# A change to a kernel

A Trainium2 kernel in Tile. Each change is traced through the code before it is run; then its result is given, and at the end why.

## The inputs

From the reference program:

~~~python
D_MODEL = 1024
BATCH = 1
SEQ = 1024
DEPTH = 2
N_A_LAYERS = DEPTH // 2
N_B_LAYERS = DEPTH - N_A_LAYERS
SSM_WIDTH = D_MODEL
GROUP = 16
N_GROUPS = SSM_WIDTH // GROUP
STATE = 64
DT_MIN = 1e-3
DT_MAX = 1e-1
N_HEADS = 16
HEAD_DIM = D_MODEL // N_HEADS
ATTN_WIDTH = N_HEADS * HEAD_DIM
Q_BLOCK = 128
EPS = 1e-6
kernel_name = "yoco_s5_fox_adaln_hybrid"
_drawn_inputs = setup_inputs
def setup_inputs(seed: int = 0) -> dict:
    key = jax.random.key(seed)
    ks = iter(jax.random.split(key, 40))
    f32 = jnp.float32
    def nrm(shape, scale):
        return scale * jax.random.normal(next(ks), shape, f32)
    D, E, G, P, NA, NB = D_MODEL, SSM_WIDTH, N_GROUPS, STATE, N_A_LAYERS, N_B_LAYERS
    AW, H = ATTN_WIDTH, N_HEADS
    inp = {}
    inp['x'] = nrm((BATCH, SEQ, D), 1.0)
    inp['c'] = nrm((BATCH, D), 1.0)
    inp['a_norm_g'] = 1.0 + nrm((NA, D), 0.02)
    inp['a_mod_w'] = nrm((NA, D, 3 * D), 0.5 * D ** -0.5)
    inp['a_mod_b'] = nrm((NA, 3 * D), 0.02)
    inp['a_w_in'] = nrm((NA, D, 2 * E), D ** -0.5)
    inp['a_log_dt'] = jax.random.uniform(next(ks), (NA, G), f32, math.log(DT_MIN), math.log(DT_MAX))
    inp['a_A_re'] = -0.5 + nrm((NA, G, P), 0.01)
    inp['a_A_im'] = math.pi * jnp.broadcast_to(jnp.arange(P, dtype=f32), (NA, G, P)) + nrm((NA, G, P), 0.01)
    inp['a_B_re'] = nrm((NA, G, P, GROUP), (2 * GROUP) ** -0.5)
    inp['a_B_im'] = nrm((NA, G, P, GROUP), (2 * GROUP) ** -0.5)
    inp['a_C_re'] = nrm((NA, G, GROUP, P), 0.5)
    inp['a_C_im'] = nrm((NA, G, GROUP, P), 0.5)
    inp['a_D'] = nrm((NA, E), 1.0)
    inp['a_w_glu'] = nrm((NA, E, E), E ** -0.5)
    inp['a_b_glu'] = nrm((NA, E), 0.02)
    inp['a_w_out'] = nrm((NA, E, D), E ** -0.5)
    inp['kv_norm_g'] = 1.0 + nrm((D,), 0.02)
    inp['kv_mod_w'] = nrm((D, 2 * D), 0.5 * D ** -0.5)
    inp['kv_mod_b'] = nrm((2 * D,), 0.02)
    inp['kv_w'] = nrm((D, 2 * AW + H), D ** -0.5)
    inp['kv_f_bias'] = jax.random.uniform(next(ks), (H,), f32, 1.0, 4.0)
    inp['k_norm_g'] = 1.0 + nrm((HEAD_DIM,), 0.02)
    inp['b_norm_g'] = 1.0 + nrm((NB, D), 0.02)
    inp['b_mod_w'] = nrm((NB, D, 3 * D), 0.5 * D ** -0.5)
    inp['b_mod_b'] = nrm((NB, 3 * D), 0.02)
    inp['b_w_in'] = nrm((NB, D, 2 * AW), D ** -0.5)
    inp['q_norm_g'] = 1.0 + nrm((NB, HEAD_DIM), 0.02)
    inp['b_w_out'] = nrm((NB, AW, D), AW ** -0.5)
    return inp
def setup_inputs(seed=0):
    import zlib
    import numpy as np
    out = dict(_drawn_inputs(seed))
    spreads = {}
    factors = {'a_norm_g': 8.0,
     'a_mod_b': 7.971,
     'a_A_re': 8.0,
     'a_b_glu': 8.0,
     'kv_norm_g': 8.0,
     'kv_mod_b': 8.0,
     'k_norm_g': 8.0,
     'b_norm_g': 8.0,
     'b_mod_b': 7.332,
     'q_norm_g': 8.0}
    for name, (base, spread) in spreads.items():
        noise = np.random.default_rng([zlib.crc32(name.encode()), seed]).standard_normal(out[name].shape)
        drawn = base * np.exp(spread * noise) if base else spread * noise
        out[name] = jnp.asarray(drawn.astype(out[name].dtype))
    for name, factor in factors.items():
        out[name] = (out[name] * factor).astype(out[name].dtype)
    return out
~~~

## The kernel

This version passes the check below. Parts that the changes do not touch are left out, as marked.

~~~python
import itertools
import math
from contextlib import ExitStack
import numpy as np
import concourse.bass as bass
import concourse.tile as tile
from concourse import mybir
from concourse.bass_utils import run_bass_kernel_spmd
from concourse.masks import make_identity
F32 = mybir.dt.float32
F32R = mybir.dt.float32r
BF16 = mybir.dt.bfloat16
AF = mybir.ActivationFunctionType
ALU = mybir.AluOpType
PSUM = bass.MemoryType.PSUM
DRAM = bass.MemoryType.DRAM
P = 128
D = 1024
KT = D // P
L = 1024
NG = 64
GC = 16
NS = 64
TC = 8
NCH = L // TC
NH = 16
HD = 64
HL = L // 2
EPS = 1e-6
BIG = 1e30
# ... lines 31 to 37 stand in the diff
           (4, 0), (5, 0), (6, 0), (7, 0), (6, 1), (7, 1), (4, 1), (5, 1))
PI_LO = 3.1415925
def trunk(tc, a, out):
    nc = tc.nc
    V, S, G, T, Q = nc.vector, nc.scalar, nc.gpsimd, nc.tensor, nc.sync
    top = ExitStack()
    with top:
        cst = top.enter_context(tc.tile_pool(name="cst", bufs=1))
        wpool = top.enter_context(tc.tile_pool(name="wpool", bufs=2))
        apool = top.enter_context(tc.tile_pool(name="apool", bufs=1))
        dram = top.enter_context(tc.tile_pool(name="dram", bufs=1, space=DRAM))
        pj = top.enter_context(tc.tile_pool(name="pj", bufs=2, space=PSUM))
        modx = ExitStack()
        modp = modx.enter_context(tc.tile_pool(name="modp", bufs=2, side="right"))
        def ctile(shape, nm, dt=F32):
            return cst.tile(shape, dt, name=nm, tag=nm)
# ... lines 54 to 56 left out
        G.memset(onesm, 1.0 / D)
        eps_t = ctile([P, 1], "eps_t")
        G.memset(eps_t, EPS)
        one_t = ctile([P, 1], "one_t")
        G.memset(one_t, 1.0)
        vecs = ctile([P, 98], "vecs")
        c_b = modp.tile([P, D], F32, name="c_b", tag="c_b", bufs=1)
        Q.dma_start(out=c_b, in_=a["c"].broadcast_to([P, D]))
        Q.dma_start(out=vecs, in_=a["vecs"])
        vec, at0 = {}, 0
        for nm, w in (("a_g", 8), ("kv_g", 8), ("b_g", 8), ("b_glu", 8), ("kg", 1), ("qg", 1), ("modb", 64)):
# ... lines 68 to 73 stand in the diff
            hi = wpool.tile(shape, F32R, name="w_hi", tag="w_hi")
            lo = wpool.tile(shape, F32R, name="w_lo", tag="w_lo")
            split(raw, hi, lo, None, l_eng)
# ... lines 77 to 99 stand in the diff
            ps = [pj.tile([P, HL], F32, name=f"pj_{nm}{i}", tag="pj") for i in range(2)]
            for ks in (range(KT - 1), range(KT - 1, KT)):
                for i in range(2):
                    project_part(ps[i], w, act, i, ks)
            return ps
        S.activation(c_b, c_b, AF.Silu)
        mod = ctile([P, 64], "mod")
        def gemv(mw, n):
# ... lines 108 to 116 stand in the diff
                mod_held.append((n, mw))
                mod_next[0] += 1
        def mod_take(behind, keep=0):
            while len(mod_held) > keep:
                n, mw = mod_held.pop(0)
                with tc.issue_after(behind):
                    gemv(mw, n)
        def mod_bias(lo, hi, nm):
            t = ctile([P, hi - lo], nm)
            V.tensor_tensor(out=t, in0=mod[:, lo:hi], in1=vec["modb"][:, lo:hi], op=ALU.add)
            return t
        def mod_scale(lo, hi, g, nm):
            t = mod_bias(lo, hi, nm)
            V.scalar_tensor_tensor(out=t, in0=t, scalar=1.0, in1=g, op0=ALU.add, op1=ALU.mult)
            V.tensor_scalar(out=t, in0=t, scalar1=-0.5, scalar2=None, op0=ALU.mult)
            return t
        def neg2_rsqrt(v, r, ps, o):
            S.activation(v, ps, AF.Identity, bias=eps_t)
            S.activation(r, v, AF.Ln)
            S.activation(r, r, AF.Exp, scale=-0.5)
            V.tensor_tensor(out=v, in0=v, in1=r, op=ALU.mult)
            V.tensor_tensor(out=v, in0=v, in1=r, op=ALU.mult)
            V.scalar_tensor_tensor(out=o, in0=v, scalar=-3.0, in1=r, op0=ALU.add, op1=ALU.mult)
        def modulated(x, k, i, s, sh, act, pool=None, l_eng=None):
            sl = slice(HL * i, HL * i + HL)
            h = pool.tile([P, HL], F32, name="hmod", tag="hmod", bufs=2) if pool else x[k][:, sl]
            S.activation(act[0][k][i], x[k][:, sl], AF.Identity, scale=s[:, k:k + 1], bias=sh[:, k:k + 1])
            V.tensor_scalar(out=h, in0=x[k][:, sl], scalar1=s[:, k:k + 1], scalar2=sh[:, k:k + 1], op0=ALU.mult, op1=ALU.add)
            (l_eng or V).tensor_tensor(out=act[1][k][i], in0=h, in1=act[0][k][i].bitcast(F32), op=ALU.subtract)
# ... lines 146 to 148 left out
        def y_rows(e):
            return y_d[e].rearrange("(i c) (g k) -> (c g) i k", c=GC, k=NCH)
        l0 = ExitStack()
        with l0:
            s5 = l0.enter_context(tc.tile_pool(name="s5", bufs=1, reuse_waits="tile"))
            x0x = ExitStack()
            xp = x0x.enter_context(tc.tile_pool(name="xp", bufs=1, reuse_waits="tile"))
            pj0 = x0x.enter_context(tc.tile_pool(name="pj0", bufs=1, space=PSUM, reuse_waits="tile"))
            tmp = x0x.enter_context(tc.tile_pool(name="s5tmp", bufs=1, reuse_waits="tile"))
# ... lines 158 to 164 left out
            def tt(o, x, y, op, eng=V):
                return eng.tensor_tensor(out=o, in0=x, in1=y, op=op).ins
            def mul(o, x, y, eng=V):
                return tt(o, x, y, ALU.mult, eng)
            def halves(nm, top_v, bot_v):
                t = (tmp if nm[0] == "s" else s5).tile([P, 1], F32, name=nm, tag=nm)
                G.memset(t[0:64], top_v)
                G.memset(t[64:128], bot_v)
# ... lines 173 to 180 left out
            G.memset(ebase, e32)
            def exp_exact(o, y, t, base):
                G.tensor_tensor(out=o, in0=base, in1=y, op=ALU.pow)
                V.tensor_scalar(out=t, in0=y, scalar1=ecorr, scalar2=1.0, op0=ALU.mult, op1=ALU.add)
# ... lines 185 to 189 left out
            V.tensor_scalar(out=ddt, in0=ident[0:NG, 0:NG], scalar1=dt1, scalar2=None, op0=ALU.mult)
            onest = tmp.tile([NG, P], F32, name="onest")
            G.memset(onest, 1.0)
            dps = pj0.tile([P, NG], F32, name="dps", tag="dps")
            T.matmul(dps[:, 0:NG], onest, ddt, start=True, stop=True)
# ... lines 195 to 202 left out
            q2 = q2x = modp.tile([P, L], F32, name="q2x", tag="q2x", bufs=1)
# ... lines 204 to 206 left out
            s_a, sc1, ga = (ctile([P, 8], nm) for nm in ("s_a", "sc1", "ga"))
            V.tensor_scalar(out=sc1, in0=vec["modb"][:, 8:16], scalar1=1.0, scalar2=None, op0=ALU.add)
            V.tensor_scalar(out=ga, in0=vec["a_g"], scalar1=-0.5, scalar2=None, op0=ALU.mult)
            u01 = [[pj0.tile([P, HL], F32, name=f"u{e}_{c}", tag=f"u{e}_{c}") for c in range(2)] for e in range(2)]
# ... lines 211 to 216 left out
            TOK = (0, 512, 768)
# ... lines 218 to 227 left out
            mps = [pj.tile([P, HL], F32, name=f"msx{i}", tag="pj") for i in range(2)]
            for k in range(KT):
# ... lines 230 to 236 left out
                for i in range(2):
                    hi, xs = act[0][k][i][:, 0:HL], xt[:, HL * i:HL * i + HL]
# ... lines 239 to 249 left out
            raw2 = wpool.tile([P, KT, P], F32, name="w_raw", tag="w_raw", bufs=1)
# ... lines 251 to 253 left out
            for k in range(KT):
                last_mod = mod_tile(k)
                hi, b = act[0][k][1][:, HL:], vec["modb"][:, k:k + 1]
# ... lines 257 to 263 left out
            for i in range(2):
                sl = slice(HL * i, HL * i + HL)
                neg2_rsqrt(vx[:, sl], q2[:, sl], mps[i], q2[:, sl])
            def chunk(w, c, nm):
                ps = pj.tile([P, HL], F32, name=f"{nm}_{c}", tag="pj")
# ... lines 269 to 276 left out
            def u_strip(e, w=None, done=(), ets=()):
# ... lines 278 to 280 left out
                for c in (2, 0, 1):
# ... lines 282 to 289 left out
                    n, k0 = width(c), TOK[c] // TC
# ... lines 291 to 295 left out
            def z_strip(e):
                w = weight_strip(a["a_w_in"][8 + e], [P, KT, P], l_eng=V)
                ez = [s5.tile([P, TC, 64], F32, name=f"ez{i}", tag="et", bufs=3) for i in range(2)]
                for c in (2, 0, 1):
# ... lines 300 to 302 left out
                    n, i, k0 = width(c), TOK[c] // HL, TOK[c] % HL // TC
# ... lines 304 to 422 left out
            s5ps = l0.enter_context(tc.tile_pool(name="s5ps", bufs=1, space=PSUM, reuse_waits="tile"))
            sbm = l0.enter_context(tc.tile_pool(name="sbm", bufs=2, reuse_waits="tile"))
            sb = l0.enter_context(tc.tile_pool(name="sb", bufs=2, reuse_waits="tile"))
# ... lines 426 to 434 left out
            def tables(e, st):
# ... lines 436 to 441 left out
                end = tt(sT, sT, cT, ALU.subtract)
# ... lines 443 to 470 left out
            def turn_in(hb, st):
                ps = s5ps.tile([P, 4, P], F32, name="pin", tag="pin", bufs=1)
                for g in range(4):
                    end = T.transpose(out=ps[:, g, :], in_=st["wm"][:, g].rearrange("p c j -> p (c j)"), identity=ident).ins
# ... lines 475 to 487 left out
            def toeplitz(e, st):
                pk = st["pk"]
                kev = sbm.tile([GC, 8, 8, GC], F32, name="kev", tag="kev", bufs=1)
                for q in range(4):
                    S.activation(kev[:, q:8:4].rearrange("c h m d -> c h (m d)"), pk[32 * q:32 * q + GC], AF.Copy)
                mi = minb[e % 2]
                for j in range(8):
                    Q.dma_start(out=mi[j:P:8, :, j:8, :], in_=kev[:, :, 0:8 - j, :])
            def load_u(e, st):
                st["uu"] = sb.tile([P, 8, NCH], F32, name="uu", tag="uu")
                loaded.append(Q.dma_start(out=st["uu"], in_=u_d[P * e:P * e + P].rearrange("(g c) j k -> (c j) g k", c=GC)).ins)
            def states_in(e, st):
                v1, v2 = big("v1"), big("v2")
                st["v"] = v1, v2
                for hb in range(2):
                    vp_ = s5ps.tile([P, 4, P], F32, name="vps", tag="vps", bufs=2)
                    for g in range(4):
                        end = T.matmul(vp_[:, g, :], st["min"][:, 4 * hb + g, :], st["uu"][:, 4 * hb + g, :], start=True, stop=True).ins
                    S.activation(v1[:, 4 * hb:4 * hb + 4], vp_, AF.Copy)
                swap_halves(v2, v1)
                return end
            def scan(e, st):
                (v1, v2), (cT, sT) = st.pop("v"), st["tab"]
                n1 = NCH - 1
                S.activation(dT[:, :, 1:], dec[:, 8 * e:8 * e + 8].unsqueeze(2).broadcast_to([P, 8, n1]), AF.Copy)
                r1 = st["r1"] = big("r1")
                G.memset(r1[:, :, 0:1], 0.0)
                mul(r1[:, :, 1:], cT[:, :, 1:], v1[:, :, 0:n1])
                mul(v2[:, :, 0:n1], sT[:, :, 1:], v2[:, :, 0:n1])
                tt(r1[:, :, 1:], r1[:, :, 1:], v2[:, :, 0:n1], ALU.add)
                r2, r3 = st["r"] = big("v1"), big("v2")
                end = V.tensor_tensor_scan(out=r2.rearrange("p g k -> p (g k)"), data0=dT.rearrange("p g k -> p (g k)"),
                                           data1=r1.rearrange("p g k -> p (g k)"), initial=0.0, op0=ALU.mult, op1=ALU.add).ins
                swap_halves(r3, r2, Q)
                return end
            def rotate_back(st):
# ... lines 524 to 526 left out
                return tt(r1, r1, sT, ALU.subtract)
            def states_out(e, st):
                r1, moa, uu, mi = st["r1"], st["moa"], st["uu"], minb[e % 2]
                yb = big("r1")
                for hb in range(2):
                    py = s5ps.tile([P, 4, P], F32, name="py", tag="py", bufs=2)
                    for g in range(4):
                        gg = 4 * hb + g
                        T.matmul(py[:, g, :], mi[:, gg].rearrange("p i c -> p (i c)"), uu[:, gg, :], start=True, stop=False)
                        end = T.matmul(py[:, g, :], moa[:, gg, 1:9].rearrange("p i c -> p (i c)"), r1[:, gg, :],
                                       start=False, stop=True).ins
                    S.activation(yb[:, 4 * hb:4 * hb + 4], py, AF.Gelu_apprx_tanh)
                G.dma_start(out=y_d[e], in_=yb.rearrange("p g k -> p (g k)"))
                st.clear()
                return end
            loaded, sts, order = [], [{} for _ in range(KT + 2)], [None, None]
            strips = itertools.chain(*[u_strip(e) for e in range(U_FIRST, KT)], *[z_strip(e) for e in range(KT)])
            def behind(i):
                return ExitStack() if order[i] is None else tc.issue_after(order[i])
            def ve(f, *xs):
                with behind(0):
                    order[0] = f(*xs)
            def te(f, *xs):
                with behind(1):
                    order[1] = f(*xs)
            def unit(n=1):
                for _ in range(n):
                    te(lambda: next(strips, order[1]))
            load_u(0, sts[0])
            unit(2)
# ... lines 557 to 559 left out
            unit()
# ... lines 561 to 564 left out
            unit()
# ... lines 566 to 568 left out
            unit()
            for e in range(KT):
                a_, b_, c_ = sts[e:e + 3]
                more = e + 1 < KT
                ve(scan, e, a_)
                unit()
                if more:
                    load_u(e + 1, b_)
                    te(turn_in, 0, b_)
                    te(taps, e + 1, 0, b_)
                    unit(2)
                    ve(products, e + 1, 1, b_)
                    te(turn_in, 1, b_)
                    te(taps, e + 1, 1, b_)
                    te(states_in, e + 1, b_)
                ve(rotate_back, a_)
                if more:
# ... lines 586 to 592 stand in the diff
            unit(99)
            def part(t, i):
                return t[:, :, 64 * i:64 * i + 64]
            def jk(t):
                return t.rearrange("p (j k) -> p j k", j=TC)
            def kj(t):
                return t.rearrange("p (k j) -> p j k", j=TC)
            def split_part(y, k, i):
                S.activation(jk(act[0][k][i]), part(y, i), AF.Copy)
                V.tensor_tensor(out=jk(act[1][k][i]), in0=part(y, i), in1=jk(act[0][k][i].bitcast(F32)), op=ALU.subtract)
            act = act_tiles()
            yls = []
            for k in range(KT):
                pool, tag = ((s5, "bb"), (s5, "bbs"), (s5, "x1m"), (s5, "x2m"), (sbm, "min_"), (s5, "ut"), (sb, "uu"), (sb, "uu"))[k]
                yls.append(pool.tile([P, TC, NCH], F32, name=f"yl{k}", tag=tag, bufs=2 if tag == "uu" else 1))
                with tc.issue_after(loaded[-1]):
                    last_y = Q.dma_start(out=yls[k], in_=y_rows(k)).ins
            for i in range(2):
                for k in range(KT - 1):
                    split_part(yls[k], k, i)
            for i in range(2):
                split_part(yls[KT - 1], KT - 1, i)
            wg = [weight_strip(a["a_w_glu"][e], [P, KT, P], V) for e in range(2)]
            psg = project_late(wg[0], act, "g0_")
        x1_d = dram.tile([D, L], F32, name="x1_d", tag="x1_d")
        mwp = modx.enter_context(tc.tile_pool(name="mwp", bufs=4, side="right", reuse_waits="tile"))
# ... lines 619 to 624 stand in the diff
            ypx = ExitStack()
            yp = ypx.enter_context(tc.tile_pool(name="yp", bufs=1, reuse_waits="tile"))
            wk = l0b.enter_context(tc.tile_pool(name="wk", bufs=2, side="right", reuse_waits="tile"))
            yd = {}
# ... lines 629 to 634 stand in the diff
                sl = slice(HL * i, HL * i + HL)
# ... lines 636 to 645 stand in the diff
                    sg_end = S.activation(sg, psg[i], AF.Sigmoid, bias=vec["b_glu"][:, 0:1]).ins
                with tc.issue_after(sg_end):
# ... lines 648 to 654 stand in the diff
                mod_take(gated, 2)
            act = act_tiles()
            for i in range(2):
                for k in range(KT):
# ... lines 659 to 665 stand in the diff
            for e, i in OUT_SEQ:
                sl = slice(HL * i, HL * i + HL)
                if e not in held:
# ... lines 669 to 678 stand in the diff
                sq = wk.tile([P, HL], F32, name="sq1", tag="sg" if seen[i] else "zs" if i else "acc", bufs=1 if seen[i] == 0 and i == 0 else 2)
                sq_end = S.activation(sq, x1[e][:, sl], AF.Square).ins
                if seen[i] == 0:
                    acc[i] = sq
                elif seen[i] < KT - 1:
                    G.tensor_tensor(out=acc[i], in0=acc[i], in1=sq, op=ALU.add)
                else:
                    if i == 0:
                        with tc.issue_after(sq_end):
                            S.preload_act_table_set("natural_log_exp_and_others")
                    mps = pj.tile([P, HL], F32, name=f"ms1_{i}", tag="pj")
                    T.matmul(mps, onesm, acc[i], start=True, stop=False)
                    T.matmul(mps, onesm, sq, start=False, stop=True)
                    v, r = wk.tile([P, HL], F32, name="rv1", tag="zs"), wk.tile([P, HL], F32, name="rr1", tag="sg")
                    neg2_rsqrt(v, r, mps, q2[:, sl])
                seen[i] += 1
        v_d = dram.tile([L, NH, 2 * HD], F32, name="v_d", tag="v_d")
# ... lines 696 to 698 left out
        l1a = ExitStack()
        with l1a:
            hp = l1a.enter_context(tc.tile_pool(name="hp", bufs=2, reuse_waits="tile"))
            nhalf = hp.tile([P, 4], F32, name="nhalf", tag="nhalf", bufs=1)
            G.memset(nhalf, -0.5)
            s_kv = mod_scale(32, 40, vec["kv_g"], "s_kv")
            sh_kv = mod_bias(24, 32, "sh_kv")
            act = act_tiles()
# ... lines 707 to 714 stand in the diff
                wide_dma.append(Q.dma_start(out=raw, in_=src).ins)
                wh = wv.tile([P, KT, 256 + NH], F32R, name="wvh", tag="wvh")
                wl = wv.tile([P, KT, 256 + NH], F32R, name="wvl", tag="wvl")
                S.activation(wh[:, :, 0:256], raw, AF.Copy)
                V.tensor_tensor(out=wl[:, :, 0:256], in0=raw, in1=wh[:, :, 0:256].bitcast(F32), op=ALU.subtract)
                if f_src is not None:
                    rf = wv.tile([P, KT, NH], F32, name="rf", tag="rf", bufs=1)
                    Q.dma_start(out=rf, in_=f_src)
                    split(rf, wh[:, :, 256:], wl[:, :, 256:], V, V)
                return wh, wl
            def token_tile(w, t, nv=256):
                wh, wl = w
                ps = psa.tile([P, 512], F32, name="tkps", tag="psa")
                i, c0 = t // 4, P * (t % 4)
                n = 0
                for k in range(KT):
                    hh, ll = act[0][k][i][:, c0:c0 + P], act[1][k][i][:, c0:c0 + P]
                    for at, wt in ((hh, wh), (hh, wl), (ll, wh)):
                        T.matmul(ps[:, 0:nv], at, wt[:, k, 0:nv], start=(n == 0), stop=(n == 3 * KT - 1))
                        n += 1
                return ps
            flog = wv.tile([P, KT, NH], F32, name="flog", tag="flog", bufs=1)
# ... lines 737 to 749 stand in the diff
                sq = hp.tile([P, 4, HD], F32, name="hsq", tag="hsq")
                ms = hp.tile([P, 4], F32, name="hms", tag="hms", bufs=3)
                pv = ps[:, 0:256].rearrange("p (h d) -> p h d", d=HD)
                S.activation(sq, pv, AF.Square)
                V.tensor_reduce(out=ms, in_=sq, op=ALU.add, axis=mybir.AxisListType.X)
                G.tensor_scalar(out=ms, in0=ms, scalar1=1.0 / HD, scalar2=EPS, op0=ALU.mult, op1=ALU.add)
                G.tensor_tensor(out=ms, in0=ms, in1=nhalf, op=ALU.pow)
                nt = hp.tile([P, 4, HD], F32, name="hnt", tag="hnt", bufs=5)
                last_nt.append(V.tensor_tensor(out=nt, in0=pv, in1=ms.unsqueeze(2).broadcast_to([P, 4, HD]), op=ALU.mult).ins)
                return nt
            def qk_half(nts, gain, pr0, i, dst):
                for pp in range(2):
                    tr = psb.tile([P, 4, P], F32, name="trps", tag="psb")
                    for t in range(4):
                        T.transpose(out=tr[:, t, :], in_=nts[t][:, 2 * pp:2 * pp + 2, :].rearrange("p h d -> p (h d)"), identity=ident)
                    tv = tr.rearrange("p t q -> p (t q)")
                    kh = hp.tile([P, HL], F32R, name="kh", tag="kh")
                    kl = hp.tile([P, HL], F32R, name="kl", tag="kl")
                    S.activation(kh, tv, AF.Copy, scale=gain)
                    last_kl.append(V.scalar_tensor_tensor(out=kl, in0=tv, scalar=gain, in1=kh.bitcast(F32),
                                                          op0=ALU.mult, op1=ALU.subtract).ins)
                    for a_, x in ((0, kh), (1, kl)):
                        Q.dma_start(out=dst[a_, P * (pr0 + pp):P * (pr0 + pp) + P, HL * i:HL * i + HL], in_=x.bitcast(F32))
            def forget_gates():
                last = 0.0
                for i in range(2):
                    ft = hp.tile([NH, HL], F32, name="ft", tag="kh")
                    fa = hp.tile([NH, HL], F32, name="fa", tag="kl")
                    ps = psb.tile([P, 512], F32, name="fps", tag="psb")
                    for t in range(4):
                        T.transpose(out=ps[0:NH, P * t:P * t + P], in_=flog[:, 4 * i + t, :], identity=ident)
                    S.activation(ft, ps[0:NH, :], AF.Identity, bias=fb_t)
                    V.scalar_tensor_tensor(out=fa, in0=ft, scalar=-1.0, in1=ft, op0=ALU.mult, op1=ALU.max)
                    S.activation(fa, fa, AF.Exp, scale=-1.0)
                    S.activation(fa, fa, AF.Ln, bias=one_t[0:NH])
                    V.scalar_tensor_tensor(out=fa, in0=ft, scalar=0.0, in1=fa, op0=ALU.min, op1=ALU.subtract)
                    V.tensor_tensor_scan(out=ft, data0=one_t[0:NH].broadcast_to([NH, HL]), data1=fa,
                                         initial=last, op0=ALU.mult, op1=ALU.add)
                    last = ft[:, HL - 1:HL]
# ... lines 789 to 794 stand in the diff
                    mod_take(last_nt[-1])
                    s_b = mod_scale(48, 56, vec["b_g"], "s_b")
                    sh_b = mod_bias(40, 48, "sh_b")
                    gate_b = mod_bias(56, 64, "gate_b")
                    V.tensor_scalar(out=gate_b, in0=gate_b, scalar1=0.5, scalar2=None, op0=ALU.mult)
                    act = act_tiles()
                    for i in range(2):
                        for k in range(KT):
                            with tc.issue_after(k0_end):
                                modulated(x1, k, i, s_b, sh_b, act, None, G if k % 3 == 1 else V)
                    lx.close()
                    modx.close()
                    at0 = top.enter_context(tc.tile_pool(name="at0", bufs=2, side="right", reuse_waits="tile"))
                    o_t = [at0.tile([P, L], F32, name=f"o_t{e}", tag=f"o_t{e}", bufs=1) for e in range(2)]
                src = a["kvq_w"]
                base = {"v": 0, "k": 4, "q": 8}[kind]
                ws = [wide(src[base + n0 + d], a["kv_wf"] if job == "v0" and d == 0 else None) for d in range(2)]
                for i in range(2):
                    for d in range(2):
                        nts = []
                        for t in range(4 * i, 4 * i + 4):
                            if kind == "v":
                                end = v_tile(n0 + d, ws[d], t)
# ... lines 818 to 829 stand in the diff
                    k0_end = last_kl[-1]
        wvx.close()
        op = top.enter_context(tc.tile_pool(name="op", bufs=1, reuse_waits="tile"))
        o_t += [op.tile([P, L], F32, name=f"o_t{e}", tag=f"o_t{e}") for e in range(2, KT)]
        at_ = top.enter_context(tc.tile_pool(name="at", bufs=2, reuse_waits="tile"))
        msk = at0.tile([P, P], BF16, name="msk", tag="msk", bufs=1)
        G.memset(msk, 0.0)
        G.affine_select(out=msk, in_=msk, compare_op=ALU.is_ge, fill=BIG, base=0, pattern=[[-1, P]], channel_multiplier=1)
        idb = at0.tile([P, P], BF16, name="idb", tag="idb", bufs=1)
        V.tensor_copy(out=idb, in_=ident)
        def head(n):
            kk = at0.tile([P, 2, L], F32R, name="kk", tag="kk")
            for r in range(2):
                G.dma_start(out=kk[HD * r:HD * r + HD], in_=k_d[:, HD * n:HD * n + HD, :].rearrange("a d t -> d a t"))
            qs = at0.tile([P, L], F32R, name="qs", tag="qs")
            for r in range(2):
                G.dma_start(out=qs[HD * r:HD * r + HD], in_=q_d[r, HD * n:HD * n + HD, :])
            vhl = at0.tile([P, KT, P], F32R, name="vhl", tag="vhl")
            G.dma_start(out=vhl, in_=v_d[:, n, :].rearrange("(t p) f -> p t f", p=P))
# ... lines 849 to 867 stand in the diff
            for qi in range(2):
                i = 2 * c + qi
                nk = P * (i + 1)
                qsl = qs[:, P * i:P * i + P]
                pr = (at0 if c < 2 else at_).tile([P, 256 * c + 256], F32, name="pr", tag=f"pr{c}")
                mx = None
                cut = nk if nk <= 512 else max(nk - 512, 512) if nk != 640 else 384
                for lo, hi in ((0, cut), (cut, nk))[:2 if nk > 512 else 1]:
                    w_ = hi - lo
                    wm_ = max(w_, 256)
                    last = hi == nk
                    sp = psb.tile([P, 512], F32, name="sp", tag="psb")
                    T.matmul(sp[:, 0:wm_], qsl, kk[:, 0, lo:lo + wm_], start=True, stop=False)
                    T.matmul(sp[:, 0:wm_], qsl, kk[:, 1, lo:lo + wm_], start=False, stop=not last)
                    if last:
                        T.matmul(sp[:, w_ - P:w_], idb, msk, start=False, stop=True)
                    m0, mx = mx, at0.tile([P, 1], F32, name="mx", tag="mx", bufs=8)
                    V.tensor_tensor_reduce(out=pr[:, lo:hi], in0=sp[:, 0:w_], in1=fb[:, lo:hi], scale=1.0,
                                           scalar=3e38 if m0 is None else m0, op0=ALU.add, op1=ALU.min, accum_out=mx)
                sm = at0.tile([P, 1], F32, name="sm", tag="sm", bufs=8)
                S.activation(pr[:, 0:nk], pr[:, 0:nk], AF.Exp, scale=-1.0, bias=mx, accum_out=sm)
                V.reciprocal(out=sm, in_=sm)
                G.tensor_scalar(out=pr[:, 0:nk], in0=pr[:, 0:nk], scalar1=sm, scalar2=0.0,
                                op0=ALU.mult, op1=ALU.add)
                prs.append(pr)
            return prs
        def values(n, hd, c, prs):
            kk, qs, vhl, fb = hd
            p, h = n // 2, n % 2
            hs = slice(64 * h, 64 * h + 64)
            os_ = slice(64 * (1 - h), 64 * (1 - h) + 64)
            nb = 2 * c + 2
            ov = pj.tile([P, 256], F32, name="ov", tag="pj")
            for b0 in range(0, nb, 4):
# ... lines 902 to 904 left out
                if b1 == nb:
                    G.memset(pth[:, b1 - b0 - 1, 0:P].bitcast(F32), 0.0)
                    G.memset(ptl[:, b1 - b0 - 1, 0:P].bitcast(F32), 0.0)
                for qi in range(2):
                    m = min(b1, 2 * c + qi + 1) - b0
                    tp = psa.tile([P, 4, P], F32, name="tp", tag="psa")
                    for b in range(m):
                        T.transpose(out=tp[:, b, :], in_=prs[qi][:, P * (b0 + b):P * (b0 + b) + P], identity=ident)
                    dst = slice(P * qi, P * qi + P)
                    S.activation(pth[:, 0:m, dst], tp[:, 0:m, :], AF.Copy)
                    V.tensor_tensor(out=ptl[:, 0:m, dst], in0=tp[:, 0:m, :],
                                    in1=pth[:, 0:m, dst].bitcast(F32), op=ALU.subtract)
                for b in range(b0, b1):
                    T.matmul(ov, vhl[:, b, :], pth[:, b - b0, :], start=(b == 0), stop=False)
                    end = T.matmul(ov, vhl[:, b, :], ptl[:, b - b0, :], start=False, stop=(b == nb - 1)).ins
            ob = at_.tile([P, 256], F32, name="ob", tag="ob")
            S.activation(ob[hs], ov[os_], AF.Copy)
            if (p, c // 2) not in ocs:
                ocs[p, c // 2] = at_.tile([P, HL], F32, name="oc", tag="oc", bufs=3)
            cl = slice(256 * (c % 2), 256 * (c % 2) + 256)
            V.tensor_tensor(out=ocs[p, c // 2][hs, cl], in0=ov[hs], in1=ob[hs], op=ALU.add)
            return end
# ... lines 927 to 937 left out
        wf, parked, act2, done = {}, {}, [], set((k, 0) for k in range(KT - 2))
        def split_o(k, i):
            split(o_t[k][:, HL * i:HL * i + HL], act2[0][k][i], act2[1][k][i])
        def residual(e, i, park=False):
            xr = at_.tile([P, HL], F32, name="xr2", tag="park" if park else "oc", bufs=2 if park else 3)
            Q.dma_start(out=xr, in_=x1_d[P * e:P * e + P, HL * i:HL * i + HL])
            return xr
        def gated(ps, e, xr):
            V.scalar_tensor_tensor(out=xr, in0=ps, scalar=gate_b[:, e:e + 1], in1=xr, op0=ALU.mult, op1=ALU.add)
        def final(ps, e, i):
            xr = parked.pop((e, i)) if (e, i) in parked else residual(e, i)
            gated(ps, e, xr)
            Q.dma_start(out=out[P * e:P * e + P, HL * i:HL * i + HL], in_=xr)
# ... lines 951 to 957 stand in the diff
            act2.extend(act_tiles())
            wf_(0), wf_(1)
            for k in range(KT - 2):
                for i in range(2):
                    split_o(k, i)
            for i in range(2):
                ps = f_tile(0, i)
                for k in range(KT - 2):
                    project_part(ps, wf_(0), act2, i, (k,), 0, KT - 3)
# ... lines 967 to 972 stand in the diff
                    while (k, 0) not in done:
                        yield
                    project_part(ps, wf_(e), act2, 0, (k,))
                    yield
                final(ps, e, 0)
                if e == 1:
                    ps = f_tile(0, 0)
                    for k in (KT - 2, KT - 1):
# ... lines 981 to 993 stand in the diff
        ends = []
        for j, (n, c) in enumerate(steps):
            if j + LOOK < len(steps):
                pend.append(ahead(j + LOOK))
            ends.append(values(n, hds[n], c, pend.pop(0)))
            with tc.issue_after(ends[j]):
                some_fill(Z_STEP if j < 60 else Z_END)
            p, h = n // 2, n % 2
            if h and c % 2:
                sl = slice(HL * (c // 2), HL * (c // 2) + HL)
                G.tensor_tensor(out=o_t[p][:, sl], in0=o_t[p][:, sl], in1=ocs.pop((p, c // 2)), op=ALU.mult)
                done.add((p, c // 2))
# ... lines 1006 to 1009 left out
        project_part(psl, wf_(1), act2, 1, range(KT - 1))
        ps = f_tile(0, 1)
        project_part(ps, wf_(0), act2, 1, (KT - 2, KT - 1), KT - 2)
        final(ps, 0, 1)
        project_part(psl, wf_(1), act2, 1, (KT - 1,))
        final(psl, 1, 1)
        for e in range(2, KT):
            for i in range(int(e < F_ROWS), 2):
                final(project(wf_(e), act2, i, f"f{e}_{i}"), e, i)
def pack(inp):
# ... lines 1020 to 1023 left out
    def cols(v):
        return v.reshape(-1, P).T
# ... lines 1026 to 1030 left out
    modw = np.concatenate([f["a_mod_w"][0].T, f["kv_mod_w"].T, f["b_mod_w"][0].T], 0)
    modb = np.concatenate([f["a_mod_b"][0], f["kv_mod_b"], f["b_mod_b"][0]])
    d = dict(
        xT=f["x"][0].T.reshape(KT, P, L).transpose(1, 0, 2),
# ... lines 1035 to 1040 left out
        A_re=f["a_A_re"][0].T, A_im=f["a_A_im"][0].T, log_dt=f["a_log_dt"][0].reshape(NG, 1),
        B_re=f["a_B_re"][0].transpose(1, 0, 2), B_im=f["a_B_im"][0].transpose(1, 0, 2),
        C_re=f["a_C_re"][0].transpose(2, 0, 1), C_im=f["a_C_im"][0].transpose(2, 0, 1),
        D=np.pad(f["a_D"].reshape(KT, 2, 4, GC).transpose(2, 3, 0, 1), ((0, 0), (0, 32 - GC), (0, 0), (0, 0))).reshape(P, 2 * KT),
# ... lines 1045 to 1048 left out
        b_wz=strips(f["b_w_in"][0][:, D:]), b_w_out=strips(f["b_w_out"][0]),
    )
    return {k: np.ascontiguousarray(v) for k, v in d.items()}
def kernel(**inputs):
# ... lines 1053 to 1060 left out
    return np.ascontiguousarray(np.asarray(r.results[0]["out_0_dram"]).T).reshape(1, L, D)
~~~

## The check

Each version is built for the chip and then run in the instruction-level simulator with its race detector on. The run must end, and the outputs must be finite and agree with the reference within bounds. A version can fail by a data race, a semaphore race, a deadlock, NaN or inf, wrong values, a read of memory that it has not written, or a refusal by the build. The simulator fills memory that was never written with NaN and refuses most reads of bytes that still belong to an earlier tile. Tile gives a tile its slot at its first write; tiles of one tag take their slots in the order in which the code first writes them, while other ready work may be reordered; a deadlock over slots is found when the kernel is built.

## Change 1, to the kernel above

~~~diff
--- before.py
+++ after.py
@@ -31,7 +31,7 @@
 MAGIC = 12582912.0
 LOOK = 2
 U_FIRST = 4
-F_ROWS, Z_END = 2, 2
+F_ROWS, Z_END = 3, 4
 Z_FIRST, Z_STEP = 8, 2
 ORDER = ((0, 0), (0, 1), (0, 2), (0, 3), (1, 0), (1, 1), (1, 2), (1, 3))
 OUT_SEQ = ((0, 0), (1, 0), (0, 1), (1, 1), (2, 0), (2, 1), (3, 0), (3, 1),
@@ -68,6 +68,7 @@
             vec[nm] = vecs[:, at0:at0 + w]
             at0 += w
         fb_t = ctile([NH, 1], "fb_t")
+        parts = [None] * 2
         def weight_strip(src, shape, l_eng=None, pool=None):
             raw = (pool or wpool).tile(shape, F32, name="w_raw", tag="w_raw", bufs=2 if pool else 1)
             Q.dma_start(out=raw, in_=src)
@@ -77,23 +78,24 @@
             return hi, lo
         def copy_on(eng, o, i):
             if eng is S:
-                S.activation(o, i, AF.Copy)
+                return S.activation(o, i, AF.Copy)
             elif eng is G:
                 G.tensor_scalar(out=o, in0=i, scalar1=1.0, scalar2=0.0, op0=ALU.mult, op1=ALU.add)
             else:
                 V.tensor_copy(out=o, in_=i)
         def split(x, hi, lo, h_eng=None, l_eng=None):
-            copy_on(h_eng or S, hi, x)
-            (l_eng or V).tensor_tensor(out=lo, in0=x, in1=hi.bitcast(F32), op=ALU.subtract)
+            h = copy_on(h_eng or S, hi, x)
+            parts[:] = h, (l_eng or V).tensor_tensor(out=lo, in0=x, in1=hi.bitcast(F32), op=ALU.subtract)
         def act_tiles(more=0):
             return [[[apool.tile([P, HL + more * i], F32R, name=f"a{p}{k}_{i}", tag=f"a{p}{k}_{i}") for i in range(2)]
                      for k in range(KT)] for p in "HL"]
         def project_part(ps, w, act, half, ks, k0=0, k1=KT - 1):
             for k in ks:
                 for n, (wt, at) in enumerate(((0, 0), (0, 1), (1, 0))):
-                    T.matmul(ps, w[wt][:, k, :], act[at][k][half], start=(k == k0 and n == 0), stop=(k == k1 and n == 2))
-        def project(w, act, half, nm):
-            ps = pj.tile([P, HL], F32, name="pj_" + nm, tag="pj")
+                    m = T.matmul(ps, w[wt][:, k, :], act[at][k][half], start=(k == k0 and n == 0), stop=(k == k1 and n == 2)).ins
+            return m
+        def project(w, act, half, nm, pool=None, tag="pj"):
+            ps = (pool or pj).tile([P, HL], F32, name="pj_" + nm, tag=tag)
             project_part(ps, w, act, half, range(KT))
             return ps
         def project_late(w, act, nm):
@@ -108,9 +110,9 @@
             V.tensor_tensor_reduce(out=mw, in0=mw, in1=c_b, scale=1.0, scalar=0.0,
                                    op0=ALU.mult, op1=ALU.add, accum_out=mod[:, n:n + 1])
         mod_next, mod_held = [2 * KT], []
-        def mod_load(behind):
+        def mod_load(behind, end=5 * KT):
             n = mod_next[0]
-            if n < 64:
+            if n < end:
                 mw = mwp.tile([P, D], F32, name="modw", tag="modw")
                 with tc.issue_after(behind):
                     Q.dma_start(out=mw, in_=a["modw"][n])
@@ -586,7 +588,7 @@
                     toeplitz(e + 1, b_)
                     ve(tables, e + 1, b_)
                 if e % 2 == 0 or not more:
-                    unit(1 if more else 2)
+                    unit(1 if more else 3)
                 if e + 2 < KT:
                     ve(products, e + 2, 0, c_)
                 te(states_out, e, a_)
@@ -619,6 +621,7 @@
         lx = ExitStack()
         xnp = lx.enter_context(tc.tile_pool(name="xnp", bufs=1, side="right", reuse_waits="tile"))
         x1 = [xnp.tile([P, L], F32, name=f"x1_{k}", tag=f"x1_{k}") for k in range(KT)]
+        psa = top.enter_context(tc.tile_pool(name="psa", bufs=3, space=PSUM, side="right", reuse_waits="tile"))
         l0b = ExitStack()
         wvx = ExitStack()
         with l0b:
@@ -629,6 +632,7 @@
             q2p = yp.tile([P, 2, TC, 64], F32, name="q2p")
             S.activation(q2p, q2x.rearrange("p (h k j) -> p h j k", h=2, j=TC), AF.Copy)
             yt = [yp.tile([P, TC, NCH], F32, name=f"yt{k}", tag=f"yt{k}") for k in range(KT)]
+            last_q = last_y
             for e, i in [(e, i) for e in range(KT - 2) for i in range(2)] + [(e, i) for i in range(2) for e in (KT - 2, KT - 1)]:
                 if i == 0 and e >= 2:
                     wg.append(weight_strip(a["a_w_glu"][e], [P, KT, P], V, wk))
@@ -636,10 +640,11 @@
                 zt = wk.tile([P, HL], F32, name="zt2", tag="zt2")
                 zs = wk.tile([P, HL], F32, name="zs", tag="zs")
                 sg = wk.tile([P, HL], F32, name="sg", tag="sg")
-                with tc.issue_after(last_y):
+                with tc.issue_after(last_q):
                     last_q = Q.dma_start(out=zt, in_=z_d[P * e:P * e + P, i]).ins
                     if i == 0:
-                        last_q = Q.dma_start(out=yt[e], in_=y_rows(e)).ins
+                        with tc.issue_after(last_q):
+                            last_q = Q.dma_start(out=yt[e], in_=y_rows(e)).ins
                 mod_load(last_q)
                 V.tensor_tensor(out=jk(zt), in0=jk(zt), in1=q2p[:, i], op=ALU.mult)
                 if e == 0:
@@ -648,7 +653,7 @@
                     S.activation(zs, zt, AF.Sigmoid, bias=biz[:, e:e + 1])
                 V.scalar_tensor_tensor(out=zs, in0=zt, scalar=biz[:, e:e + 1], in1=zs, op0=ALU.add, op1=ALU.mult)
                 if e:
-                    ps = project(wg[e], act, i, f"g{e}_{i}")
+                    ps = project(wg[e], act, i, f"g{e}_{i}", psa, "psa")
                     S.activation(sg, ps, AF.Sigmoid, bias=vec["b_glu"][:, e:e + 1])
                 V.tensor_tensor(out=zs, in0=sg, in1=zs, op=ALU.mult)
                 gated = V.tensor_tensor(out=part(yt[e], i), in0=part(yt[e], i), in1=jk(zs), op=ALU.mult).ins
@@ -659,7 +664,6 @@
                     split_part(yt[k], k, i)
             ypx.close()
             wv = wvx.enter_context(tc.tile_pool(name="wv", bufs=2, reuse_waits="tile"))
-            psa = top.enter_context(tc.tile_pool(name="psa", bufs=3, space=PSUM, side="right", reuse_waits="tile"))
             psb = top.enter_context(tc.tile_pool(name="psb", bufs=3, space=PSUM, side="right", reuse_waits="tile"))
             gate_a = mod_bias(16, 24, "gate_a")
             held, acc, seen = {}, [None] * 2, [0, 0]
@@ -669,10 +673,11 @@
                     if len(held) == 2:
                         del held[min(held, key=lambda n: held[n][0])]
                     held[e] = (len(seen) + sum(seen), weight_strip(a["a_w_out"][e], [P, KT, P], V, wk))
+                    last_part = parts[1].ins
                 xr = wk.tile([P, HL], F32, name="xr", tag="zt2")
                 xd = Q.dma_start(out=xr, in_=a["xT"][:, e, sl]).ins
                 mod_load(xd)
-                ps = project(held[e][1], act, i, f"o{e}_{i}")
+                ps = project(held[e][1], act, i, f"o{e}_{i}", psa, "psa")
                 mod_take(V.scalar_tensor_tensor(out=kj(x1[e][:, sl]), in0=jk(ps), scalar=gate_a[:, e:e + 1], in1=kj(xr),
                                                 op0=ALU.mult, op1=ALU.add).ins, 2)
                 G.dma_start(out=x1_d[P * e:P * e + P, sl], in_=x1[e][:, sl])
@@ -707,8 +712,9 @@
             for i in range(2):
                 sl = slice(HL * i, HL * i + HL)
                 for k in range(KT):
-                    (G if k % 2 else V).tensor_tensor(out=x1[k][:, sl], in0=x1[k][:, sl], in1=q2[:, sl], op=ALU.mult)
-                    modulated(x1, k, i, s_kv, sh_kv, act, xnp, G if k % 3 == 1 else V)
+                    with tc.issue_after(last_part):
+                        V.tensor_tensor(out=x1[k][:, sl], in0=x1[k][:, sl], in1=q2[:, sl], op=ALU.mult)
+                        modulated(x1, k, i, s_kv, sh_kv, act, xnp)
             wide_dma, last_kl, last_nt = [], [], []
             def wide(src, f_src=None):
                 raw = wv.tile([P, KT, 256], F32, name="wvr", tag="wvr", bufs=1)
@@ -737,13 +743,13 @@
             def v_tile(qd, w, t):
                 nv = 256 + (NH if qd == 0 else 0)
                 ps = token_tile(w, t, nv)
-                vt = wv.tile([P, 4, 2, HD], F32R, name="vt", tag="vt")
+                vt = hp.tile([P, 4, 2, HD], F32R, name="vt", tag="kh" if t % 2 else "kl")
                 pv = ps[:, 0:256].rearrange("p (h d) -> p h d", d=HD)
                 S.activation(vt[:, :, 0, :], pv, AF.Copy)
                 vl = V.tensor_tensor(out=vt[:, :, 1, :], in0=pv, in1=vt[:, :, 0, :].bitcast(F32), op=ALU.subtract).ins
                 if qd == 0:
                     V.tensor_copy(out=flog[:, t, :], in_=ps[:, 256:nv])
-                Q.dma_start(out=v_d[P * t:P * t + P, 4 * qd:4 * qd + 4, :], in_=vt.rearrange("p h a d -> p h (a d)").bitcast(F32))
+                G.dma_start(out=v_d[P * t:P * t + P, 4 * qd:4 * qd + 4, :], in_=vt.rearrange("p h a d -> p h (a d)").bitcast(F32))
                 return vl
             def qk_tile(w, t):
                 ps = token_tile(w, t)
@@ -789,6 +795,20 @@
                     Q.dma_start(out=f_d[:, HL * i:HL * i + HL], in_=ft)
             qgm = ctile([P, 1], "qgm")
             V.tensor_scalar(out=qgm, in0=vec["qg"], scalar1=-HD ** -0.5, scalar2=None, op0=ALU.mult)
+            def z_strips_b():
+                w = weight_strip(a["b_wz"][0], [P, KT, P], l_eng=G)
+                for p in range(KT):
+                    w1 = weight_strip(a["b_wz"][p + 1], [P, KT, P], l_eng=G) if p + 1 < KT else None
+                    for i in range(2):
+                        sl = slice(HL * i, HL * i + HL)
+                        ps = pj.tile([P, HL], F32, name=f"zb{p}_{i}", tag="pj")
+                        for k in range(KT):
+                            yield project_part(ps, w, act, i, (k,))
+                        S.activation(o_t[p][:, sl], ps, AF.Tanh, scale=0.5)
+                        V.scalar_tensor_tensor(out=o_t[p][:, sl], in0=o_t[p][:, sl], scalar=1.0, in1=ps, op0=ALU.add, op1=ALU.mult)
+                    w = w1
+            z_fill = z_strips_b()
+            last_half = ExitStack()
             for j, job in enumerate(("v0", "v2", "k0", "k2", "q0", "q2")):
                 kind, n0 = job[0], int(job[1])
                 if job == "q0":
@@ -818,12 +838,18 @@
                             else:
                                 nts.append(qk_tile(ws[d], t))
                                 end = last_nt[-1]
-                            if t % 2:
+                            if t % 2 and job != "v0":
                                 mod_take(end, 1)
-                                mod_load(wide_dma[-1])
+                                mod_load(wide_dma[-1], 8 * KT)
                         if kind != "v":
                             gain = vec["kg"] if kind == "k" else qgm
+                            if job == "q2" and i and d:
+                                for _ in range(Z_FIRST):
+                                    with tc.issue_after(last_nt[-3]):
+                                        behind_z = next(z_fill)
+                                last_half.enter_context(tc.issue_after(behind_z))
                             qk_half(nts, gain, 2 * (n0 + d), i, k_d if kind == "k" else q_d)
+                last_half.close()
                 if job == "v0":
                     forget_gates()
                 elif job == "k0":
@@ -849,19 +875,6 @@
             fb = at0.tile([P, L], F32, name="fb", tag="fb")
             Q.dma_start(out=fb, in_=f_d[n:n + 1, :].broadcast_to([P, L]))
             return kk, qs, vhl, fb
-        def z_strips_b():
-            w = weight_strip(a["b_wz"][0], [P, KT, P], l_eng=G)
-            for p in range(KT):
-                w1 = weight_strip(a["b_wz"][p + 1], [P, KT, P], l_eng=G) if p + 1 < KT else None
-                for i in range(2):
-                    sl = slice(HL * i, HL * i + HL)
-                    ps = pj.tile([P, HL], F32, name=f"zb{p}_{i}", tag="pj")
-                    for k in range(KT):
-                        project_part(ps, w, act, i, (k,))
-                        yield
-                    S.activation(o_t[p][:, sl], ps, AF.Tanh, scale=0.5)
-                    V.scalar_tensor_tensor(out=o_t[p][:, sl], in0=o_t[p][:, sl], scalar=1.0, in1=ps, op0=ALU.add, op1=ALU.mult)
-                w = w1
         def scores(hd, c):
             kk, qs, vhl, fb = hd
             prs = []
@@ -951,7 +964,13 @@
         def f_tile(e, i, pool=None):
             return (pool or pj).tile([P, HL], F32, name=f"f{e}_{i}", tag="psb" if pool else "pj")
         def wf_(e):
-            if e not in wf:
+            if e == 2 and e not in wf:
+                w = at0.tile([P, 2, KT, P], F32R, name="wf2", tag="kk")
+                raw = wpool.tile([P, KT, P], F32, name="w_raw", tag="w_raw", bufs=1)
+                Q.dma_start(out=raw, in_=a["b_w_out"][e])
+                wf[e] = w[:, 0], w[:, 1]
+                split(raw, *wf[e])
+            elif e not in wf:
                 wf[e] = weight_strip(a["b_w_out"][e], [P, KT, P], G if e < 2 else V)
             return wf[e]
         def first_rows():
@@ -967,6 +986,7 @@
                     yield
                 parked[0, i] = residual(0, i, True)
                 gated(ps, 0, parked[0, i])
+            wf_(2)
             for e in range(1, F_ROWS):
                 ps = f_tile(e, 0)
                 for k in range(KT):
@@ -981,13 +1001,13 @@
                         project_part(ps, wf_(0), act2, 0, (k,), KT - 2)
                         yield
                     final(ps, 0, 0)
-        fill = itertools.chain(z_strips_b(), first_rows())
+        fill = itertools.chain(z_fill, first_rows())
         def some_fill(m):
             for _ in range(m):
                 next(fill, None)
         pend = []
         for j in range(LOOK):
-            with tc.issue_after(last_nt[-3]):
+            if j:
                 some_fill(Z_FIRST)
             pend.append(ahead(j))
         some_fill(Z_FIRST)
~~~

### Trace

1. The diff, in order.
   - `F_ROWS` goes 2→3 and `Z_END` 2→4.
   - `parts` records the pair of instructions of the last `split`; `copy_on` returns only for S.
   - `project_part` returns its last matmul; `project` takes a pool and a tag.
   - `mod_load` gains `end=5 * KT`, replacing 64.
   - The last S5 `unit` takes 3.
   - `psa` (3 PSUM banks) opens before `l0b`, and the g and o projections use it.
   - The z and y loads chain on `last_q`.
   - The x1 normalise moves to V behind `last_part`.
   - `vt` moves to `hp` tags kh/kl and its store moves to G.
   - `z_strips_b` moves up, and 8 of its yields run inside job q2.
   - `mod_take`/`mod_load` skip job v0, and later jobs load to 64.
   - `wf_(2)` uses `at0` tag kk.

2. `parts[:] = h, ...tensor_tensor(...)`: with `h_eng` V or G, `copy_on` returns None, so `parts[0]` is None. The one printed reader is `last_part = parts[1].ins`, which follows a `weight_strip` and gets a V instruction. The first OUT_SEQ entry has e=0 with `held` empty, so `last_part` is bound before l1a reads it.

3. Is PSUM over-full with the earlier `psa`? `pj` has 2 banks. `s5ps` belongs to `l0`, and `psa` comes after that scope. Then 2+3=5, and `psb` with 3 makes 8, the bank count the Trainium skill gives for PSUM. A [P, 512] F32 tile is 2048 bytes, one bank. `psg` keeps the two `pj` banks while e≥1 uses `psa`, so no bank is shared.

4. `mod_load` with its new end needs the counter run by hand. `mod_next` starts at 2*KT=16. `mod_take(x, keep)` pops only `while len(mod_held) > keep`, and `gemv` is what writes `mod[:, n:n + 1]`.
   - l0b gating loop: 6*2+4=16 trips, each `mod_load(last_q)` then `mod_take(gated, 2)`. Trip 1 loads 16, held [16]. Trip 2: [16,17]. Trip 3 loads 18 and takes 16. After trip 16, n=32 and held is [30,31].
   - OUT_SEQ: 16 trips, each `mod_load(xd)` then `mod_take(..., 2)`. Trip 1 loads 32 and takes 30. Trip 8 loads 39 and takes 37; n=40, held [38,39]. Trip 9: `if n < end` is 40<40, no load, and length 2 is not above keep 2, so nothing is taken. Trips 10 to 16 repeat this.

   Before the change the same 16 trips reached n=48 with [46,47] held, so columns up to 45 were written. Now columns 38 and 39 remain held.

5. Who reads columns 38 and 39 first? In l1a, `s_kv = mod_scale(32, 40, vec["kv_g"], "s_kv")` calls `mod_bias(32, 40, ...)`, which does `V.tensor_tensor(out=t, in0=mod[:, lo:hi], ...)`: it reads mod columns 32 to 39. Could a take lie between? Lines 679 to 695 are printed and hold none. Lines 696 to 698 are left out; `k_d`, `q_d` and `f_d` have no printed definition and are needed from there on, right after `v_d`, but those lines are not seen. The next printed take is `mod_take(end, 1)` in the job loop, now under `job != "v0"`, hence in v2, well after `s_kv` in the code. Tile orders a later write after an earlier read, so that take cannot supply the value.

6. Are those bytes written under another name? `mod = ctile([P, 64], "mod")` has its own tag in `cst` with bufs=1, the first pool opened. No printed line fills it. `last_mod = mod_tile(k)` runs for k in 0 to 7, and `mod_next` starts at 16, so the hidden early part covers columns below 16. Columns 38 and 39 have never been written at the `s_kv` read. They become `s_kv` columns 6 and 7, the scales of `modulated` for k=6 and 7.

7. Later mod counts: v2 loads 40 to 47, k0 48 to 55, k2 56 to 63, and at q0 `mod_take(last_nt[-1])` empties the list before `s_b`. The b columns are complete; only the kv scale falls short.

8. `vt` under kh/kl: 4*2*64=512 F32R elements, the same as kh's [P, HL]. Its G store reads `bitcast(F32)` into `v_d` F32, so no cast arises. Tile releases each slot behind that DMA.

9. `z_strips_b` in q2: `act` is the b activation assigned at q0, and `o_t` then has two entries. Eight yields stop at k=7 of p=0, i=0, before `o_t[0]` is written, so `o_t[2]` is not needed yet. Fills before the main loop stay 8+8+8=24. `last_half` closes after each job, and an empty ExitStack closes harmlessly.

10. Does `wf_(2)` under kk lock out a head? It is 2*8*128=2048 elements, equal to kk's 2*1024. z ends at call 128, at j=51. If the 12 pieces of rows 0 yield once each, call 141 falls at j=58, after `ahead(60)` has been traced, and with four steps per head in order that starts head 15. The step order is in left-out lines, so this remains likely rather than shown. A kk slot then belongs to head 14, whose last scores came earlier.

11. `last_q` nesting only adds same-queue order on Q. `F_ROWS`=3 makes first rows cover e=1 and 2, and `int(e < F_ROWS)` skips (2, 0) at the end, so each output row is stored once.

12. Weighing: the kk slot is the only other tight place and looks sized to fit. The mod shortfall comes at every schedule, since program order puts the only printed gemv of 38 and 39 behind `s_kv`. The reservation is a take in lines 696 to 698. The forecast is a read of SBUF never written, met at `s_kv`.

Verdict before the run: it reads memory that it has not written, or goes out of bounds (chance of passing: 17 in 100).

### Result

The version read memory that it had not written, or went out of bounds.

~~~text
RuntimeError: Attempt to read data for sbuf tensor mod_89 (id: 13) accessed memory that's partially uninitialized
~~~

## Trying a fix

Step 5 already found this: `mod_89` is the `mod` tile, and `s_kv` reads its columns 32 to 39 while 38 and 39 are still in `mod_held`. A repair must run both held gemvs before that read; a full take there does so and keeps `end=5 * KT`.

~~~diff
--- before.py
+++ after.py
@@ -707,4 +707,5 @@
             nhalf = hp.tile([P, 4], F32, name="nhalf", tag="nhalf", bufs=1)
             G.memset(nhalf, -0.5)
+            mod_take(last_part)
             s_kv = mod_scale(32, 40, vec["kv_g"], "s_kv")
             sh_kv = mod_bias(24, 32, "sh_kv")
~~~

`mod_take(last_part)` empties `mod_held`, so columns 38 and 39 are written in program order before `s_kv`. The edge points to an earlier V instruction, so it adds no cycle. Job v2 then starts empty and loads 40 to 47, and the take at q0 still ends the list at 63. The remaining risk is a second fault hidden so far, such as one in the early z pieces. That leaves passing more likely than not. Chance of passing: 77 in 100.

The patched version passed the check.

The pass confirms that running the two held gemvs before `s_kv` clears the fault; the patched version was not run on a chip. The patch cures it, since columns 38 and 39 are now written before they are read, and keeps `end=5 * KT`. The forecast's remaining risks did not show.

## Why change 1 failed

The rule that decides is the check's: most reads of bytes never written are refused, this one by V among them, and a write that comes later in program order cannot supply an earlier read. Before the change, the limit of 64 protected these lines: loads went on through OUT_SEQ and pushed the kv columns out of the held list. By the code, a chip would be harmed: `s_kv` columns 6 and 7 would be built from whatever the slot held (not run).

The trace in hindsight. Steps 4 and 5 decided it, and their counts hold when recounted. Step 5 left lines 696 to 698 open; the failure, and the pass once a take was put before `s_kv`, show that no take there empties the held list: the added take would then have changed nothing. Step 6 assumed that a hidden part writes the columns below 16; no printed line reads those columns of `mod`, so the pass does not settle that, and the cause does not rest on it. Step 10 assumed a step order in left-out lines, and the patched version keeps that code, so its doubt closes: a deadlock over slots is found when the kernel is built.

To carry over. When a limit is put on a loop that loads ahead and a consumer keeps some entries back, count to the last trip and check that the held entries are drained before the first read of their results.
